# A change to a kernel

A Trainium2 kernel in Tile. Each change is traced through the code before it is run; then its result is given, and at the end why.

## The inputs

From the reference program:

~~~python
D_MODEL = 1024
BATCH = 1
SEQ = 1024
DEPTH = 1
DEC_BATCH = 1
DEC_SEQ = 32
PAST_LEN = 512
CHUNK = 64
RET_HEADS = 4
RET_DK = 128
RET_DV = 128
SB_HEADS = 8
SB_DH = 64
SB_BLOCK = 128
MIX_WIDTH = RET_HEADS * RET_DV + SB_HEADS * SB_DH
N_MEM = 256
MEM_HEADS = 4
MEM_DH = D_MODEL // MEM_HEADS
D_FF = 2816
CONV_W = 3
ROPE_BASE = 10000.0
LN_EPS = 1e-5
RMS_EPS = 1e-6
DN_ALPHA = (2.0 * DEPTH) ** 0.25
DN_BETA = (8.0 * DEPTH) ** -0.25
IN_SIZES = (RET_HEADS * RET_DK, RET_HEADS * RET_DK, RET_HEADS * RET_DV, RET_HEADS * RET_DV,
            SB_HEADS * SB_DH, SB_HEADS * SB_DH, SB_HEADS * SB_DH)
IN_WIDTH = sum(IN_SIZES)
IN_SPLITS = tuple(int(s) for s in np.cumsum(IN_SIZES)[:-1])
kernel_name = "retention_stickbreaking_hybrid_stream_step"
_first_inputs = setup_inputs
_narrow_inputs = setup_inputs
~~~

The reference program's inputs, by name, type and shape:

~~~text
x_prompt: float32 [1, 1024, 1024]
x_sample: float32 [1, 32, 1024]
cache_sb_k: float32 [1, 1, 8, 512, 64]
cache_sb_v: float32 [1, 1, 8, 512, 64]
state_ret: float32 [1, 1, 4, 128, 128]
state_ffn_conv: float32 [1, 1, 2, 5632]
cache_mem_k: float32 [1, 1, 4, 256, 256]
cache_mem_v: float32 [1, 1, 4, 256, 256]
mem_prompt: float32 [1, 256, 1024]
w_in: float32 [1, 1024, 3584]
w_o: float32 [1, 1024, 1024]
ln1_g: float32 [1, 1024]
ln1_b: float32 [1, 1024]
w_q_mem: float32 [1, 1024, 1024]
w_k_mem: float32 [1, 1024, 1024]
w_v_mem: float32 [1, 1024, 1024]
w_o_mem: float32 [1, 1024, 1024]
ln2_g: float32 [1, 1024]
ln2_b: float32 [1, 1024]
w_up: float32 [1, 1024, 5632]
conv_w: float32 [1, 3, 5632]
conv_b: float32 [1, 5632]
w_down: float32 [1, 2816, 1024]
ln3_g: float32 [1, 1024]
ln3_b: float32 [1, 1024]
~~~

## The kernel

This version passes the check below. Parts that the changes do not touch are left out, as marked.

~~~python
import math
from contextlib import ExitStack
import numpy as np
import concourse.bass as bass
import concourse.tile as tile
from concourse import mybir
from concourse._compat import with_exitstack
F32 = mybir.dt.float32
F32R = mybir.dt.float32r
AF = mybir.ActivationFunctionType
ALU = mybir.AluOpType
PSUM = bass.MemoryType.PSUM
D = 1024
KT = 8
NP = 1024
NS = 32
NT = NP + NS
NCH = 3
CWS = (384, 384, 288)
CO = (0, 384, 768)
RH = 4
SBH = 8
SDH = 64
PAST = 512
NMEM = 256
MH = 4
MDH = 256
DFF = 2816
NF = DFF // 128
LN_EPS = 1e-5
RMS_EPS = 1e-6
ALPHA = 2.0 ** 0.25
C_COS, C_SIN, C_QD, C_KD, C_MASK, C_INV, C_VAL, C_ID = 0, 576, 1152, 1156, 1160, 1288, 1320, 1352
C_W = 1480
GAMMA = [1.0 - 2.0 ** (-5.0 - h) for h in range(RH)]
# ... lines 36 to 58 left out
def trunk(ctx: ExitStack, tc: tile.TileContext, I, O):
    nc = tc.nc
    ET = ctx.enter_context
    dma = nc.sync.dma_start
    dma_out = nc.sync.dma_start
    def pool(name, space=None, side=None):
        kw = {"space": space} if space is not None else {}
        if side:
            kw["side"] = side
        return tc.tile_pool(name=name, bufs=1, reuse_waits="tile", **kw)
    dr = ET(tc.tile_pool(name="dr", bufs=1, space=bass.MemoryType.DRAM))
    qT_s = dr.tile([512, NT], F32, name="qT_s")
    mix_s = dr.tile([8, 128, KT, 128], F32, name="mix_s")
    mixs_s = dr.tile([128, KT, NS], F32, name="mixs_s")
    o_s = dr.tile([8, 128, KT, 128], F32, name="o_s")
    os_s = dr.tile([128, KT, NS], F32, name="os_s")
    x1_s = dr.tile([NT, D], F32, name="x1_s")
    x2_s = dr.tile([NT, D], F32, name="x2_s")
    cpool = ET(tc.tile_pool(name="cpool", bufs=1))
    wp = ET(tc.tile_pool(name="wp", bufs=9))
    rawp = ET(tc.tile_pool(name="rawp", bufs=4))
    xa = ET(tc.tile_pool(name="xa", bufs=1))
    ident = cpool.tile([128, 128], F32, name="ident")
    mhalf = cpool.tile([128, 1], F32, name="mhalf")
    nc.gpsimd.memset(mhalf, -0.5)
    def raw_tile(shape, name):
        return rawp.tile(shape, F32, name=name, tag="raw")
    def split(raw, hi, lo):
        nc.scalar.copy(hi, raw)
        nc.vector.tensor_tensor(out=lo, in0=raw, in1=hi.bitcast(F32), op=ALU.subtract)
    def load_w(src, shape, name):
        raw = raw_tile(shape, "r" + name)
        dma(out=raw, in_=src)
        hi = wp.tile(shape, F32R, name=name + "h", tag="w")
        lo = wp.tile(shape, F32R, name=name + "l", tag="w")
        split(raw, hi, lo)
        return hi, lo
    def rsqrt(out, var, eps):
        nc.gpsimd.tensor_scalar(out=out, in0=var, scalar1=eps, scalar2=None, op0=ALU.add)
        nc.gpsimd.tensor_tensor(out=out, in0=out, in1=mhalf[:out.shape[0]], op=ALU.pow)
    def mm(out, lhsT, rhs, start, stop):
        nc.tensor.matmul(out, lhsT, rhs, start=start, stop=stop)
    def activations(name):
        return [xa.tile([128, KT, 2, w], F32R, name=f"{name}{c}", tag=f"xc{c}") for c, w in enumerate(CWS)]
    def weave(main, side):
        tm, ts = sum(c for c, _ in main), sum(c for c, _ in side)
        side, dm, ds = list(side), 0.0, 0.0
        for c, f in main:
            f()
            dm += c
            while side and ds + 0.5 * side[0][0] <= dm / tm * ts:
                ds += side[0][0]
                side.pop(0)[1]()
        for _, f in side:
            f()
    PARTS = ((0, 3), (3, 6), (6, 8))
    def feat_chunk(acc, wh, wl, X, ks=(0, KT)):
        for k in range(*ks):
            xh, xl = X(k)
            mm(acc, wh[:, k], xh, k == 0, False)
            mm(acc, wh[:, k], xl, False, False)
            mm(acc, wl[:, k], xh, False, k == KT - 1)
    def chunk_of(XC, c):
        return lambda k: (XC[c][:, k, 0], XC[c][:, k, 1])
    def fold_sample(out, acc):
        nc.scalar.copy(out, acc[32:64, :out.shape[1]])
        nc.vector.tensor_tensor(out=out, in0=acc[0:32, :out.shape[1]], in1=out, op=ALU.add)
    PSM = ExitStack()
    ps = PSM.enter_context(pool("ps", PSUM))
    RP = ExitStack()
    rp_ = RP.enter_context(pool("rp", side="right"))
    SBP = ExitStack()
    sb = SBP.enter_context(pool("sb"))
    def acc_tile():
        return ps.tile([128, 512], F32, name="acc", tag="acc", bufs=2)
    def tr_tile():
        return ps.tile([128, 512], F32, name="tr", tag="tr", bufs=2)
    XC = activations("x")
    def load_x(c):
        for j in range(4):
            raw = raw_tile([128, 2, CWS[c]], f"rx{c}_{j}")
            dma(out=raw, in_=I[f"xT{c}"][:, 2 * j:2 * j + 2])
            split(raw, XC[c][:, 2 * j:2 * j + 2, 0], XC[c][:, 2 * j:2 * j + 2, 1])
    def qk_chunk(m, w, c):
        st = {}
        def part(p):
            if p == 0:
                st["acc"] = acc_tile()
            acc = st["acc"]
            feat_chunk(acc[:, :CWS[c]], w[m][0], w[m][1], chunk_of(XC, c), PARTS[p])
            if p == 2:
                ev = rp_.tile([128, 512], F32, name="ev", tag="ev", bufs=2)
                nc.scalar.copy(ev[:, :CWS[c]], acc[:, :CWS[c]])
                dst = qT_s if m < 4 else O["kT"]
                dma_out(out=dst[128 * (m % 4):128 * (m % 4) + 128, CO[c]:CO[c] + CWS[c]], in_=ev[:, :CWS[c]])
        return [(len(range(*PARTS[p])) * 3 * CWS[c] * 0.00042, lambda p=p: part(p)) for p in range(3)]
    first = {}
    first[0] = load_w(I["wqk"][0], [128, KT, 128], "wqk0")
    load_x(0)
    first[4] = load_w(I["wqk"][4], [128, KT, 128], "wqk4")
    first[1] = load_w(I["wqk"][1], [128, KT, 128], "wqk1")
    load_x(1)
    first[5] = load_w(I["wqk"][5], [128, KT, 128], "wqk5")
# ... lines 162 to 166 left out
    cst = rp_.tile([128, C_ID], F32, name="cst")
    dma(out=cst, in_=I["consts"][:, 0:C_ID])
    dma(out=ident, in_=I["consts"][:, C_ID:C_ID + 128])
    xs = rp_.tile([128, KT, 64], F32R, name="xs")
    nc.gpsimd.tensor_copy(out=xs.rearrange("p k (a b) -> p k a b", a=2), in_=XC[2][:, :, :, 256:288].bitcast(F32))
    def token_tile(acc, W, t, ks=(0, KT)):
        for k in range(*ks):
            wh, wl = (x[:, k % 2] for x in W[k // 2])
            if t < 8:
                xc, sl = XC[t // 3], slice(128 * (t % 3), 128 * (t % 3) + 128)
                mm(acc, xc[:, k, 0, sl], wh, k == 0, False)
                mm(acc, xc[:, k, 0, sl], wl, False, False)
                mm(acc, xc[:, k, 1, sl], wh, False, k == KT - 1)
            else:
                mm(acc[:64], xs[:, k], wh, k == 0, False)
                mm(acc[:64], xs[:, k], wl, False, k == KT - 1)
    Wv = [load_w(I["wv"][u], [128, 2, 512], f"wv{u}") for u in range(4)]
    for t in range(9):
        acc = acc_tile()
        token_tile(acc, Wv, t)
        n = 128 if t < 8 else NS
        ev = rp_.tile([128, 512], F32, name="ev", tag="ev", bufs=2)
# ... lines 189 to 193 left out
    def retention_weights(h):
        return [load_w(I["wret"][h, u], [128, 2, 512], f"wr{h}_{u}") for u in range(4)]
    RW, RS = {}, {}
    def retention_tile(h, t):
        n = 128 if t < 8 else NS
        st = {}
        def load():
            if t == 0:
                RW[h] = retention_weights(h)
        def part(p):
            if p == 0:
                st["acc"] = acc_tile()
            token_tile(st["acc"], RW[h], t, PARTS[p])
        def post():
            if t < 8:
                src = st["acc"]
            else:
                src = rp_.tile([128, 512], F32, name="ev", tag="ev", bufs=2)
# ... lines 212 to 214 left out
            ra = rp_.tile([128, 2, 2, 64], F32, name="ra", tag="ra", bufs=2)
            rb = rp_.tile([128, 2, 2, 64], F32, name="rb", tag="rb", bufs=1)
# ... lines 217 to 223 left out
            sg = rp_.tile([128, 128], F32, name="sg", tag="sg", bufs=2)
            nc.scalar.activation(sg[:n], src[:n, 384:512], AF.Sigmoid)
            vr = rp_.tile([128, 128], F32, name="vr", tag="vr", bufs=2)
# ... lines 227 to 232 left out
        def turn():
            tr = tr_tile()
            nc.tensor.transpose(tr[:, 0:n], st["q"], ident[:n, :n])
            nc.tensor.transpose(tr[:, 128:128 + n], st["k"], ident[:n, :n])
            qk = rp_.tile([128, 2, 128], F32, name="qk", tag="qk", bufs=2)
            nc.scalar.copy(qk[:, :, :n], tr[:, 0:256].rearrange("p (a b) -> p a b", a=2)[:, :, :n])
            st.update(qT=qk[:, 0, :n], kT=qk[:, 1, :n])
        def scores():
            rp = ps.tile([128, 512], F32, name="rps", tag="rps", bufs=1)
            mm(rp[:n, 0:n], st["kT"], st["qT"], True, True)
            sm = rp_.tile([128, 128], F32, name="sm", tag="sm", bufs=1)
            nc.vector.tensor_tensor(out=sm[:n, :n], in0=rp[:n, 0:n], in1=cst[:n, C_MASK:C_MASK + n], op=ALU.mult)
            st.update(rp=rp, sm=sm)
        def mix():
            if t == 0:
                S = None
            elif t < 8:
                S = RS[h]
            else:
                S = rp_.tile([128, 128], F32, name="S", tag="S", bufs=3)
# ... lines 253 to 258 left out
            sq = rp_.tile([128, 128], F32, name="sq", tag="sq", bufs=1)
            ss = rp_.tile([128, 1], F32, name="ss", tag="ss", bufs=2)
# ... lines 261 to 263 left out
            S_new = rp_.tile([128, 128], F32, name="S", tag="S", bufs=3)
# ... lines 265 to 275 left out
        def store():
            tr2 = tr_tile()
            nc.tensor.transpose(tr2[:, 0:n], st["sg"][:n], ident[:n, :n])
            ro = rp_.tile([128, 128], F32, name="ro", tag="ro", bufs=2)
            nc.scalar.copy(ro[:, :n], tr2[:, 0:n])
            dma_out(out=mix_s[t, :, h] if t < 8 else mixs_s[:, h], in_=ro[:, :n])
        return dict(load=load, part=part, post=post, turn=turn, scores=scores, mix=mix, store=store, n=n)
    def retention_steps(tiles):
        T = [retention_tile(h, t) for h, t in tiles]
        N = len(T)
# ... lines 286 to 312 left out
    def z_tile():
        return ps.tile([128, 512], F32, name="z", tag="z", bufs=2)
    def pv_tile():
        return ps.tile([128, 512], F32, name="pv", tag="pv", bufs=1)
    def fold_o(pv, e, w):
        ot = sb.tile([128, 256], F32, name="ot", tag="ot", bufs=2)
        sl = slice(64 * e, 64 * e + 64)
        nc.scalar.copy(ot[sl, :w], pv[64:128, :w])
        nc.vector.tensor_tensor(out=ot[sl, :w], in0=pv[0:64, :w], in1=ot[sl, :w], op=ALU.add)
        return ot[sl, :w]
    def dup_load(raw, src):
        dma(out=raw[0:64], in_=src)
        dma(out=raw[64:128], in_=src)
    def stick_head(hd):
        m, e = hd // 2, hd % 2
        rows = slice(64 * hd, 64 * hd + 64)
        H, F, AT = {}, {}, {}
        def prepare():
# ... lines 331 to 336 left out
            q = sb.tile([128, NP], F32R, name="sq_", tag="sbq", bufs=2)
            nc.scalar.copy(q, qr)
            nc.vector.tensor_tensor(out=q[64:128], in0=qr[64:128], in1=q[64:128].bitcast(F32), op=ALU.subtract)
            kh = sb.tile([128, 1088], F32R, name="kh", tag="kst", bufs=3)
            kl = sb.tile([128, 1088], F32R, name="kl", tag="kst", bufs=3)
            split(kr, kh[:, :NP], kl[:, :NP])
            v = sb.tile([128, 10, 128], F32R, name="v", tag="sbv", bufs=2)
            split(vr, v[:, 0:8, 0:64], v[:, 0:8, 64:128])
            H.update(q=q, kh=kh, kl=kl, v=v)
        def score(i):
# ... lines 347 to 350 left out
            f = sb.tile([128, NP], F32, name="f", tag="f", bufs=2)
            b = sb.tile([128, NP], F32, name="b", tag="b", bufs=2)
# ... lines 353 to 369 left out
        def turn(i, g):
            half = i % 2
            if half == 0 and g == 0:
                for gg in range((i + 5) // 4):
                    AT[gg] = tuple(sb.tile([128, 4, 256], F32R, name=x, tag="at", bufs=4) for x in ("ath", "atl"))
                jz = i + 1
                for x in AT[jz // 4]:
                    nc.gpsimd.memset(x[:, jz % 4, 0:128].bitcast(F32), 0.0)
            j0, j1 = 4 * g, min(4 * g + 4, i + 1)
            tr = tr_tile()
            for j in range(j0, j1):
                nc.tensor.transpose(tr[:, 128 * (j - j0):128 * (j - j0) + 128], F[i][:, 128 * j:128 * j + 128], ident)
            src = tr[:, :128 * (j1 - j0)].rearrange("p (a b) -> p a b", b=128)
            ah, al = AT[g]
            dsl = slice(128 * half, 128 * half + 128)
            split(src, ah[:, 0:j1 - j0, dsl], al[:, 0:j1 - j0, dsl])
        def value(i):
            pv = pv_tile()
            for j in range(i + 1):
                ah, al = AT[j // 4]
                mm(pv[:, :256], H["v"][:, j], ah[:, j % 4], j == 0, False)
                mm(pv[:, :256], H["v"][:, j], al[:, j % 4], False, j == i)
            o = fold_o(pv, e, 256)
            dma_out(out=mix_s[i - 1:i + 1, 64 * e:64 * e + 64, 4 + m].rearrange("t p c -> p t c"),
                    in_=o.rearrange("p (t c) -> p t c", t=2))
# ... lines 395 to 401 left out
    NK = PAST + NS
    def stick_sample(m):
        H = {}
        def prepare():
# ... lines 406 to 410 left out
            qr = sb.tile([128, 2, NS], F32, name="qrs", tag="qrs", bufs=1)
# ... lines 412 to 416 left out
            kh = sb.tile([128, 2, NK], F32R, name="kh", tag="kst", bufs=3)
            kl = sb.tile([128, 2, NK], F32R, name="kl", tag="kst", bufs=3)
            split(kr, kh, kl)
            v = sb.tile([128, 5, 2, 128], F32R, name="v", tag="sbv", bufs=2)
            split(vr[:, 0:4], v[:, 0:4, :, 0:64], v[:, 0:4, :, 64:128])
            split(vr[:NS, 4], v[:NS, 4, :, 0:64], v[:NS, 4, :, 64:128])
            q = sb.tile([128, 2, 64], F32R, name="qs", tag="qs", bufs=1)
# ... lines 424 to 429 left out
        def score():
            q, kh, kl = H["q"], H["kh"], H["kl"]
            f = sb.tile([128, NP], F32, name="f", tag="f", bufs=2)
            b = sb.tile([128, NP], F32, name="b", tag="b", bufs=2)
# ... lines 434 to 446 left out
        def turn():
            b = H["b"]
            tr = tr_tile()
            ah = sb.tile([128, 5, 64], F32R, name="ath", tag="at", bufs=4)
            al = sb.tile([128, 5, 64], F32R, name="atl", tag="at", bufs=4)
            for j in range(5):
                cw = 128 if j < 4 else NS
                nc.tensor.transpose(tr[:cw, 64 * j:64 * j + 64], b[:64, 128 * j:128 * j + cw], ident[:64, :64])
            split(tr[:, 0:256].rearrange("p (a b) -> p a b", b=64), ah[:, 0:4], al[:, 0:4])
            split(tr[:NS, 256:320], ah[:NS, 4], al[:NS, 4])
            H.update(ah=ah, al=al)
        def value():
            v, ah, al = H["v"], H["ah"], H["al"]
            for e in range(2):
                pv = pv_tile()
                for j in range(5):
                    n = 128 if j < 4 else NS
                    mm(pv[:, :NS], v[:n, j, e], ah[:n, j, 32 * e:32 * e + 32], j == 0, False)
                    mm(pv[:, :NS], v[:n, j, e], al[:n, j, 32 * e:32 * e + 32], False, j == 4)
                o = fold_o(pv, e, NS)
                dma_out(out=mixs_s[64 * e:64 * e + 64, 4 + m], in_=o)
        return (2.0, prepare), [((2.5, score), [(2.0, turn), (2.0, value)])]
    def stick_steps():
# ... lines 470 to 473 left out
        pending = []
        for n, (_, blocks) in enumerate(jobs):
            for i, (score, rest) in enumerate(blocks):
                out.append(score)
                out += pending
                pending = rest
                if i == max(0, len(blocks) - 4) and n + 1 < len(jobs):
                    out.append(jobs[n + 1][0])
        return out + pending
    QW = {}
    def load_qk(m):
        QW[m] = load_w(I["wqk"][m], [128, KT, 128], f"wqk{m}")
    main = []
    for m in (2, 6, 3, 7):
        main.append((0.01, lambda m=m: load_qk(m)))
        for c in range(NCH):
            main += qk_chunk(m, QW, c)
    ret = retention_steps([(h, t) for h in range(RH) for t in range(9)])
    NEND = 3 * 31
    weave(main + ret[:NEND], stick_steps())
    SBP.close()
    a8 = ET(tc.tile_pool(name="a8", bufs=8, reuse_waits="tile"))
    def load_wo(src, name, n_w=0):
        W = []
        for k in range(KT):
            if k >= KT - n_w:
                W.append(load_w(src[128 * k:128 * k + 128], [128, D], f"{name}{k}"))
                continue
            raw = raw_tile([128, D], f"r{name}{k}")
            dma(out=raw, in_=src[128 * k:128 * k + 128])
            w = a8.tile([128, 2, D], F32R, name=f"{name}{k}", tag="a8")
            split(raw, w[:, 0], w[:, 1])
            W.append((w[:, 0], w[:, 1]))
        return W
    WO = load_wo(I["wo"], "wo")
    for _, f in ret[NEND:]:
# ... lines 510 to 512 left out
    def layer_norm(p, r, n, g, b, out, g_eng=None, b_eng=None):
        st = p.tile([128, 2, 6], F32, name="st", tag="st", bufs=3)
        for s in range(2):
            nc.vector.bn_stats(out=st[:n, s], in_=r[:n, 512 * s:512 * s + 512])
        mv = p.tile([128, 2], F32, name="mv", tag="mv", bufs=3)
        nc.vector.bn_aggr(out=mv[:n], in_=st[:n])
        rs = p.tile([128, 2], F32, name="rs", tag="rs", bufs=3)
        rsqrt(rs[:n, 0:1], mv[:n, 1:2], LN_EPS)
        nc.vector.scalar_tensor_tensor(out=rs[:n, 1:2], in0=mv[:n, 0:1], scalar=-1.0, in1=rs[:n, 0:1],
                                       op0=ALU.mult, op1=ALU.mult)
        nc.scalar.activation(r[:n], r[:n], AF.Identity, scale=rs[:n, 0:1], bias=rs[:n, 1:2])
        (g_eng or nc.vector).tensor_tensor(out=r[:n], in0=r[:n], in1=g[:n], op=ALU.mult)
        (b_eng or nc.vector).tensor_tensor(out=out[:n], in0=r[:n], in1=b[:n], op=ALU.add)
    def load_gb(t, i):
        for j, nm in enumerate(("g", "b")):
            dma(out=t[:, j], in_=I[f"ln{i}_{nm}"].partition_broadcast(128))
        return t[:, 0], t[:, 1]
    def out_proj(p, psp, W, src, src_s, resid, lni, XT, x_out, m_slot):
        g, b = load_gb(p.tile([128, 2, D], F32, name="gb"), lni)
        for t in range(9):
            n = 128 if t < 8 else NS
            rows = slice(128 * t, 128 * t + n)
            mr = raw_tile([128, KT, n], f"mr{lni}_{t}")
            dma(out=mr, in_=src[t] if t < 8 else src_s)
            xr = raw_tile([128, D], f"xr{lni}_{t}")
            dma(out=xr[:n], in_=resid[rows])
            mh, ml, both = m_slot(n)
            split(mr, mh, ml)
            r = p.tile([128, D], F32, name="r", tag="r", bufs=3)
            for s in range(2):
                cs = slice(512 * s, 512 * s + 512)
                acc = psp.tile([128, 512], F32, name="acc", tag="acc2", bufs=4)
                for k in range(KT):
                    wh, wl = W[k]
                    if t < 8:
                        mm(acc, mh[:, k], wh[:, cs], k == 0, False)
                        mm(acc, mh[:, k], wl[:, cs], False, False)
                        mm(acc, ml[:, k], wh[:, cs], False, k == KT - 1)
                    else:
                        mm(acc[:64], both[:, k], wh[:, cs], k == 0, False)
                        mm(acc[:64], both[:, k], wl[:, cs], False, k == KT - 1)
                if t < 8:
                    nc.vector.scalar_tensor_tensor(out=r[:, cs], in0=xr[:, cs], scalar=ALPHA, in1=acc,
                                                   op0=ALU.mult, op1=ALU.add)
                else:
                    fold_sample(r[:NS, cs], acc)
                    nc.vector.scalar_tensor_tensor(out=r[:NS, cs], in0=xr[:NS, cs], scalar=ALPHA, in1=r[:NS, cs],
                                                   op0=ALU.mult, op1=ALU.add)
            layer_norm(p, r, n, g, b, r)
            dma_out(out=x_out[rows], in_=r[:n])
            off = 128 * (t % 3) if t < 8 else 256
            dst = XT[min(t // 3, 2)]
            for gq in range(2):
                tr = psp.tile([128, 4, 128], F32, name="trx", tag="trx", bufs=2)
                for j in range(4):
                    k = 4 * gq + j
                    nc.tensor.transpose(tr[:, j, :n], r[:n, 128 * k:128 * k + 128], ident[:n, :n])
                ks = slice(4 * gq, 4 * gq + 4)
                split(tr[:, :, :n], dst[:, ks, 0, off:off + n], dst[:, ks, 1, off:off + n])
    def w_slots(n):
        if n == 128:
            return tuple(wp.tile([128, KT, 128], F32R, name=x, tag="w") for x in ("mh", "ml")) + (None,)
        both = wp.tile([128, KT, 64], F32R, name="ms", tag="w")
        return both[:, :, 0:32], both[:, :, 32:64], both
    def a8_slots(n):
        if n == 128:
            x = a8.tile([128, 2, KT, 128], F32R, name="mhl", tag="a8")
            return x[:, 0], x[:, 1], None
        both = a8.tile([128, KT, 64], F32R, name="ms", tag="a8")
        return both[:, :, 0:32], both[:, :, 32:64], both
    X1 = activations("x1")
    with pool("p2", side="right") as p2, pool("ps2", PSUM) as ps2:
        out_proj(p2, ps2, WO, mix_s, mixs_s, I["x"], 1, X1, x1_s, w_slots)
    MT = [load_w(I["memT"][g], [128, 4, NMEM], f"mt{g}") for g in range(2)]
    def mem_t(k):
        return MT[k // 4][0][:, k % 4], MT[k // 4][1][:, k % 4]
    P3 = ExitStack()
    p3 = P3.enter_context(pool("p3", side="right"))
    ps3 = P3.enter_context(pool("ps3", PSUM))
    def kv_store(acc, dst_h, dst_l, out):
        ev = p3.tile([128, 256], F32, name="ev3", tag="ev3", bufs=2)
        nc.scalar.copy(ev, acc)
        nc.vector.tensor_copy(out=dst_h, in_=ev)
        nc.vector.tensor_tensor(out=dst_l, in0=ev, in1=dst_h.bitcast(F32), op=ALU.subtract)
        dma_out(out=out, in_=ev)
    def acc3():
        return ps3.tile([128, 512], F32, name="acc3", tag="acc3", bufs=3)
    def memory_kv(h):
        kv = a8.tile([128, 2, 4, 256], F32R, name="kv", tag="a8")
        for d in range(2):
            m = 2 * h + d
            wh, wl = load_w(I["wkm"][m], [128, KT, 128], f"wkm{m}")
            acc = acc3()
            feat_chunk(acc[:, :NMEM], wh, wl, mem_t)
            kv_store(acc[:, :NMEM], kv[:, 0, d], kv[:, 1, d], O["mkT"][128 * m:128 * m + 128])
        accs = [acc3(), acc3()]
        for u in range(2):
            wh, wl = load_w(I["wvm"][h, u], [128, 4, 256], f"wvm{h}_{u}")
            for t in range(2):
                for j in range(4):
                    k = 4 * u + j
                    mh, ml = (x[:, 128 * t:128 * t + 128] for x in mem_t(k))
                    mm(accs[t][:, :256], mh, wh[:, j], k == 0, False)
                    mm(accs[t][:, :256], mh, wl[:, j], False, False)
                    mm(accs[t][:, :256], ml, wh[:, j], False, k == KT - 1)
        for t in range(2):
            kv_store(accs[t][:, :256], kv[:, 0, 2 + t], kv[:, 1, 2 + t],
                     O["mv"][128 * t:128 * t + 128, MDH * h:MDH * h + MDH])
        return kv
    def cached_kv(h):
        raw = raw_tile([128, 4, 256], f"ckv{h}")
        dma(out=raw[:, 0:2], in_=I["cmk"][h])
        dma(out=raw[:, 2:4], in_=I["cmv"][h].rearrange("(t p) d -> p t d", p=128))
        kv = a8.tile([128, 2, 4, 256], F32R, name="kvs", tag="a8")
        split(raw, kv[:, 0], kv[:, 1])
        return kv
    def memory_head(h, Q, kv, blk):
        tiles = (2 * blk, 2 * blk + 1) if blk < 4 else (8,)
        w = 256 if blk < 4 else NS
        pT = p3.tile([128, 2, 2, 256], F32R, name="pT", tag="pT", bufs=2)
        for ti, t in enumerate(tiles):
            n = 128 if t < 8 else NS
            cs = slice(128 * t, 128 * t + n)
            sc = ps3.tile([128, 256], F32, name="sc", tag="sc", bufs=2)
            for d in range(2):
                mm(sc[:n], Q[d][:, 0, cs], kv[:, 0, d], d == 0, False)
                mm(sc[:n], Q[d][:, 0, cs], kv[:, 1, d], False, False)
                mm(sc[:n], Q[d][:, 1, cs], kv[:, 0, d], False, d == 1)
            mx = p3.tile([128, 1], F32, name="mx", tag="mx", bufs=3)
            nc.vector.reduce_max(out=mx[:n], in_=sc[:n], axis=mybir.AxisListType.X)
            nc.vector.tensor_scalar(out=mx[:n], in0=mx[:n], scalar1=-0.0625, scalar2=None, op0=ALU.mult)
            ex = p3.tile([128, 256], F32, name="ex", tag="ex", bufs=3)
            sm = p3.tile([128, 1], F32, name="sm3", tag="sm3", bufs=3)
            nc.scalar.activation(ex[:n], sc[:n], AF.Exp, scale=0.0625, bias=mx[:n], accum_out=sm[:n])
            nc.vector.reciprocal(out=sm[:n], in_=sm[:n])
            nc.vector.tensor_scalar(out=ex[:n], in0=ex[:n], scalar1=sm[:n], scalar2=None, op0=ALU.mult)
            tr = ps3.tile([128, 2, 128], F32, name="tr3", tag="tr3", bufs=2)
            for j in range(2):
                nc.tensor.transpose(tr[:, j, :n], ex[:n, 128 * j:128 * j + 128], ident[:n, :n])
            split(tr[:, :, :n], pT[:, 0, :, 128 * ti:128 * ti + n], pT[:, 1, :, 128 * ti:128 * ti + n])
        ot = p3.tile([128, 2, 256], F32, name="ot3", tag="ot3", bufs=2)
        ov = ps3.tile([128, 2, 256], F32, name="ov", tag="ov", bufs=1)
        for m in range(2):
            ms = slice(128 * m, 128 * m + 128)
            for j in range(2):
                mm(ov[:, m, :w], kv[:, 0, 2 + j, ms], pT[:, 0, j, :w], j == 0, False)
                mm(ov[:, m, :w], kv[:, 0, 2 + j, ms], pT[:, 1, j, :w], False, False)
                mm(ov[:, m, :w], kv[:, 1, 2 + j, ms], pT[:, 0, j, :w], False, j == 1)
        nc.scalar.copy(ot[:, :, :w], ov[:, :, :w])
        for m in range(2):
            if blk < 4:
                dma_out(out=o_s[2 * blk:2 * blk + 2, :, 2 * h + m].rearrange("t p c -> p t c"),
                        in_=ot[:, m].rearrange("p (t c) -> p t c", t=2))
            else:
                dma_out(out=os_s[:, 2 * h + m], in_=ot[:, m, :w])
    for h in range(MH):
        kv = memory_kv(h)
        Q = []
        for m in (2 * h, 2 * h + 1):
            wh, wl = load_w(I["wqm"][m], [128, KT, 128], f"wqm{m}")
            q = a8.tile([128, 2, NT], F32R, name="qm", tag="a8")
            for c in range(NCH):
                sl = slice(CO[c], CO[c] + CWS[c])
                acc = acc3()
                feat_chunk(acc[:, :CWS[c]], wh, wl, chunk_of(X1, c))
                split(acc[:, :CWS[c]], q[:, 0, sl], q[:, 1, sl])
            Q.append(q)
        memory_head(h, Q, cached_kv(h), 4)
        for blk in range(4):
            memory_head(h, Q, kv, blk)
    P3.close()
    WM = load_wo(I["wom"], "wom", n_w=3)
    X2 = activations("x2")
    with pool("p3b", side="right") as p3b, pool("ps3b", PSUM) as ps3b:
        out_proj(p3b, ps3b, WM, o_s, os_s, x1_s, 2, X2, x2_s, a8_slots)
    p4 = ET(pool("p4", side="right"))
    ps4 = ET(pool("ps4", PSUM))
    UW = NT + 4
    HW = NT + 2
    cw = p4.tile([128, 2 * NF, 4], F32, name="cw")
    dma(out=cw, in_=I["conv"])
    cstate = p4.tile([128, 2 * NF, 2], F32, name="cstate")
    dma(out=cstate, in_=I["cstate"])
    cout = p4.tile([128, 2 * NF, 4], F32, name="cout")
    ACC = [a8.tile([128, 2, D], F32, name=f"accd{i}", tag="a8") for i in range(5)]
    def conv_half(m):
        wh, wl = load_w(I["wup"][m], [128, KT, 128], f"wup{m}")
        u = p4.tile([128, UW], F32, name="u", tag="u", bufs=2)
        nc.gpsimd.memset(u[:, 0:2], 0.0)
        nc.gpsimd.tensor_copy(out=u[:, NP + 2:NP + 4], in_=cstate[:, m])
        for c in range(NCH):
            acc = ps4.tile([128, 512], F32, name="acc4", tag="acc4", bufs=4)
            feat_chunk(acc[:, :CWS[c]], wh, wl, chunk_of(X2, c))
            np_ = min(CWS[c], NP - CO[c])
            nc.scalar.copy(u[:, 2 + CO[c]:2 + CO[c] + np_], acc[:, :np_])
            if c == 2:
                nc.scalar.copy(u[:, NP + 4:UW], acc[:, np_:CWS[c]])
        nc.gpsimd.tensor_copy(out=cout[:, m, 0:2], in_=u[:, NP:NP + 2])
        nc.gpsimd.tensor_copy(out=cout[:, m, 2:4], in_=u[:, UW - 2:UW])
        cv = p4.tile([128, HW], F32, name="cv", tag="cv", bufs=2)
        nc.vector.tensor_scalar(out=cv, in0=u[:, 2:UW], scalar1=cw[:, m, 2:3], scalar2=cw[:, m, 3:4],
                                op0=ALU.mult, op1=ALU.add)
        nc.vector.scalar_tensor_tensor(out=cv, in0=u[:, 1:UW - 1], scalar=cw[:, m, 1:2], in1=cv,
                                       op0=ALU.mult, op1=ALU.add)
        nc.vector.scalar_tensor_tensor(out=cv, in0=u[:, 0:UW - 2], scalar=cw[:, m, 0:1], in1=cv,
                                       op0=ALU.mult, op1=ALU.add)
        return cv
    for grp in range(NF // 2):
        H, HS, WD = [], [], []
        for i in (2 * grp, 2 * grp + 1):
            ca = conv_half(i)
            nc.scalar.activation(ca, ca, AF.Silu)
            cg = conv_half(NF + i)
            nc.vector.tensor_tensor(out=ca, in0=ca, in1=cg, op=ALU.mult)
            hid = a8.tile([128, 2, NP], F32R, name="hid", tag="a8")
            hs = p4.tile([128, 64], F32R, name="hs", tag="hs", bufs=2)
            split(ca[:, :NP], hid[:, 0], hid[:, 1])
            split(ca[:, NP + 2:HW], hs[:, 0:32], hs[:, 32:64])
            H.append(hid)
            HS.append(hs)
            WD.append(load_w(I["wdown"][128 * i:128 * i + 128], [128, D], f"wd{i}"))
        for t in range(9):
            n = 128 if t < 8 else NS
            dn = ps4.tile([128, 2, 512], F32, name="dn", tag="dn", bufs=2)
            for s in range(2):
                cs = slice(512 * s, 512 * s + 512)
                for i in range(2):
                    wh, wl = WD[i]
                    if t < 8:
                        ts_ = slice(128 * t, 128 * t + 128)
                        mm(dn[:, s], H[i][:, 0, ts_], wh[:, cs], i == 0, False)
                        mm(dn[:, s], H[i][:, 0, ts_], wl[:, cs], False, False)
                        mm(dn[:, s], H[i][:, 1, ts_], wh[:, cs], False, i == 1)
                    else:
                        mm(dn[:64, s], HS[i], wh[:, cs], i == 0, False)
                        mm(dn[:64, s], HS[i], wl[:, cs], False, i == 1)
            a = ACC[t // 2][:n, t % 2]
            dnf = dn.rearrange("p a b -> p (a b)")
            if grp == 0:
                xr = raw_tile([128, D], f"x2r{t}")
                dma(out=xr[:n], in_=x2_s[128 * t:128 * t + n])
                nc.vector.scalar_tensor_tensor(out=a, in0=xr[:n], scalar=ALPHA, in1=dnf[:n], op0=ALU.mult, op1=ALU.add)
            else:
                nc.vector.tensor_tensor(out=a, in0=dnf[:n], in1=a, op=ALU.add)
            if t == 8:
                fs = p4.tile([128, D], F32, name="fs", tag="cv", bufs=2)
                nc.scalar.copy(fs[:NS], dnf[32:64])
                nc.vector.tensor_tensor(out=a, in0=a, in1=fs[:NS], op=ALU.add)
    dma_out(out=O["cout"], in_=cout)
    g3, b3 = load_gb(a8.tile([128, 2, D], F32, name="gb3", tag="a8"), 3)
    for t in range(9):
        n = 128 if t < 8 else NS
        a = ACC[t // 2][:, t % 2]
        layer_norm(p4, a, n, g3, b3, a, g_eng=nc.gpsimd if t % 2 else nc.vector,
                   b_eng=nc.vector if t % 2 else nc.gpsimd)
        dma_out(out=O["y"][128 * t:128 * t + n], in_=a[:n])
OUTS = {"y": (NT, D), "kT": (512, NT), "v": (NT, 512), "st_p": (RH, 128, 128), "st_s": (RH, 128, 128),
        "cout": (128, 2 * NF, 4), "mkT": (D, NMEM), "mv": (NMEM, D)}
def lay_out(i):
    a = {k: np.asarray(v) for k, v in i.items()}
# ... lines 773 to 775 left out
    def kblocks(w, kk, nb):
        K, N = w.shape
        return c(w.reshape(K // (128 * kk), kk, 128, N // nb, nb).transpose(3, 0, 2, 1, 4))
    def mtiles(w):
        return kblocks(w, 8, 128)[:, 0]
    r = w_in[:, :2048].reshape(D, 4, RH, 128).transpose(0, 2, 1, 3).reshape(D, 2048)
    ck = a["cache_sb_k"][0, 0].reshape(4, 2, PAST, SDH)
    cv = a["cache_sb_v"][0, 0].reshape(4, 2, 4, 128, SDH)
    cmk = a["cache_mem_k"][0, 0]
    conv = np.concatenate([a["conv_w"][0], a["conv_b"]], 0)
    return {
        "consts": constants(),
        "x": x,
        **{f"xT{j}": c(x.T[:, CO[j]:CO[j] + CWS[j]].reshape(KT, 128, CWS[j]).transpose(1, 0, 2)) for j in range(NCH)},
        "wv": kblocks(w_in[:, 3072:], 2, 512)[0],
        "wqk": mtiles(w_in[:, 2048:3072]),
        "wret": kblocks(r, 2, 512),
        "ck": c(ck.transpose(0, 3, 1, 2)),
        "cv": c(cv.transpose(0, 3, 2, 1, 4).reshape(4, 128, 4, 128)),
        "state_ret": c(a["state_ret"][0, 0]),
        "memT": c(a["mem_prompt"][0].T.reshape(2, 4, 128, NMEM).transpose(0, 2, 1, 3)),
        "wkm": mtiles(a["w_k_mem"][0]),
        "wvm": kblocks(a["w_v_mem"][0], 4, 256),
        "wo": c(a["w_o"][0]),
        "wqm": mtiles(a["w_q_mem"][0]),
        "cmk": c(cmk.transpose(0, 2, 1).reshape(MH, 2, 128, NMEM).transpose(0, 2, 1, 3)),
        "cmv": c(a["cache_mem_v"][0, 0]),
        "wom": c(a["w_o_mem"][0]),
        "wup": mtiles(a["w_up"][0]),
        "wdown": c(a["w_down"][0]),
        "conv": c(conv.reshape(4, 2 * NF, 128).transpose(2, 1, 0)),
        "cstate": c(a["state_ffn_conv"][0, 0].reshape(2, 2 * NF, 128).transpose(2, 1, 0)),
        **{f"ln{j}_{s}": c(a[f"ln{j}_{s}"][0]) for j in (1, 2, 3) for s in "gb"},
    }
def gather(r):
    c = np.ascontiguousarray
    kT = r["kT"].reshape(SBH, SDH, NT).transpose(0, 2, 1)
    v = r["v"].reshape(NT, SBH, SDH).transpose(1, 0, 2)
    co = r["cout"].transpose(2, 1, 0).reshape(4, 2 * DFF)
    mk = r["mkT"].reshape(MH, MDH, NMEM).transpose(0, 2, 1)
    mv = r["mv"].reshape(NMEM, MH, MDH).transpose(1, 0, 2)
    out = (r["y"][None, :NP], r["y"][None, NP:], kT[None, None, :, :NP], v[None, None, :, :NP],
           r["st_p"][None, None], co[None, None, :2], mk[None, None], mv[None, None],
           kT[None, None, :, NP:], v[None, None, :, NP:], r["st_s"][None, None], co[None, None, 2:])
    return tuple(c(o) for o in out)
def build(nc, arrays):
    I = {k: nc.dram_tensor("in_" + k, v.shape, F32, kind="ExternalInput").ap() for k, v in arrays.items()}
    O = {k: nc.dram_tensor("out_" + k, s, F32, kind="ExternalOutput").ap() for k, s in OUTS.items()}
    with tile.TileContext(nc) as tc:
        trunk(tc, I, O)
def kernel(**inputs):
    import concourse.bacc as bacc
    from concourse.bass_utils import run_bass_kernel_spmd
    nc = bacc.Bacc("TRN2", target_bir_lowering=False, num_devices=1)
    arrays = lay_out(inputs)
    build(nc, arrays)
    r = run_bass_kernel_spmd(nc, [{"in_" + k: v for k, v in arrays.items()}], core_ids=[0])
    return gather({k: r.results[0]["out_" + k] for k in OUTS})
~~~

## The check

Each version is built for the chip and then run in the instruction-level simulator with its race detector on. The run must end, and the outputs must be finite and agree with the reference within bounds. A version can fail by a data race, a semaphore race, a deadlock, NaN or inf, wrong values, a read of memory that it has not written, or a refusal by the build. The simulator fills memory that was never written with NaN and refuses most reads of bytes that still belong to an earlier tile. Tile gives a tile its slot at its first write; tiles of one tag take their slots in the order in which the code first writes them, while other ready work may be reordered; a deadlock over slots is found when the kernel is built.

## Change 1, to the kernel above

~~~diff
--- before.py
+++ after.py
@@ -529,7 +529,18 @@
         return t[:, 0], t[:, 1]
     def out_proj(p, psp, W, src, src_s, resid, lni, XT, x_out, m_slot):
         g, b = load_gb(p.tile([128, 2, D], F32, name="gb"), lni)
-        for t in range(9):
+        def transposes(t, n, r):
+            off = 128 * (t % 3) if t < 8 else 256
+            dst = XT[min(t // 3, 2)]
+            for gq in range(2):
+                tr = psp.tile([128, 4, 128], F32, name="trx", tag="trx", bufs=2)
+                for j in range(4):
+                    k = 4 * gq + j
+                    nc.tensor.transpose(tr[:, j, :n], r[:n, 128 * k:128 * k + 128], ident[:n, :n])
+                ks = slice(4 * gq, 4 * gq + 4)
+                split(tr[:, :, :n], dst[:, ks, 0, off:off + n], dst[:, ks, 1, off:off + n])
+        pending = None
+        for t in (0, 1, 2, 3, 4, 5, 8, 6, 7):
             n = 128 if t < 8 else NS
             rows = slice(128 * t, 128 * t + n)
             mr = raw_tile([128, KT, n], f"mr{lni}_{t}")
@@ -558,17 +569,12 @@
                     fold_sample(r[:NS, cs], acc)
                     nc.vector.scalar_tensor_tensor(out=r[:NS, cs], in0=xr[:NS, cs], scalar=ALPHA, in1=r[:NS, cs],
                                                    op0=ALU.mult, op1=ALU.add)
+            if pending:
+                transposes(*pending)
             layer_norm(p, r, n, g, b, r)
             dma_out(out=x_out[rows], in_=r[:n])
-            off = 128 * (t % 3) if t < 8 else 256
-            dst = XT[min(t // 3, 2)]
-            for gq in range(2):
-                tr = psp.tile([128, 4, 128], F32, name="trx", tag="trx", bufs=2)
-                for j in range(4):
-                    k = 4 * gq + j
-                    nc.tensor.transpose(tr[:, j, :n], r[:n, 128 * k:128 * k + 128], ident[:n, :n])
-                ks = slice(4 * gq, 4 * gq + 4)
-                split(tr[:, :, :n], dst[:, ks, 0, off:off + n], dst[:, ks, 1, off:off + n])
+            pending = (t, n, r)
+        transposes(*pending)
     def w_slots(n):
         if n == 128:
             return tuple(wp.tile([128, KT, 128], F32R, name=x, tag="w") for x in ("mh", "ml")) + (None,)
@@ -596,17 +602,22 @@
         nc.vector.tensor_tensor(out=dst_l, in0=ev, in1=dst_h.bitcast(F32), op=ALU.subtract)
         dma_out(out=out, in_=ev)
     def acc3():
-        return ps3.tile([128, 512], F32, name="acc3", tag="acc3", bufs=3)
+        return ps3.tile([128, 512], F32, name="acc3", tag="acc3", bufs=2)
     def memory_kv(h):
-        kv = a8.tile([128, 2, 4, 256], F32R, name="kv", tag="a8")
-        for d in range(2):
+        st = {}
+        def keys(d):
+            if d == 0:
+                st["kv"] = KV[h] = a8.tile([128, 2, 4, 256], F32R, name="kv", tag="a8")
+            kv = st["kv"]
             m = 2 * h + d
             wh, wl = load_w(I["wkm"][m], [128, KT, 128], f"wkm{m}")
             acc = acc3()
             feat_chunk(acc[:, :NMEM], wh, wl, mem_t)
             kv_store(acc[:, :NMEM], kv[:, 0, d], kv[:, 1, d], O["mkT"][128 * m:128 * m + 128])
-        accs = [acc3(), acc3()]
-        for u in range(2):
+        def values(u):
+            if u == 0:
+                st["accs"] = [acc3(), acc3()]
+            accs, kv = st["accs"], st["kv"]
             wh, wl = load_w(I["wvm"][h, u], [128, 4, 256], f"wvm{h}_{u}")
             for t in range(2):
                 for j in range(4):
@@ -615,10 +626,10 @@
                     mm(accs[t][:, :256], mh, wh[:, j], k == 0, False)
                     mm(accs[t][:, :256], mh, wl[:, j], False, False)
                     mm(accs[t][:, :256], ml, wh[:, j], False, k == KT - 1)
-        for t in range(2):
-            kv_store(accs[t][:, :256], kv[:, 0, 2 + t], kv[:, 1, 2 + t],
-                     O["mv"][128 * t:128 * t + 128, MDH * h:MDH * h + MDH])
-        return kv
+                if u == 1:
+                    kv_store(accs[t][:, :256], kv[:, 0, 2 + t], kv[:, 1, 2 + t],
+                             O["mv"][128 * t:128 * t + 128, MDH * h:MDH * h + MDH])
+        return [(2.6, lambda: keys(0)), (2.6, lambda: keys(1)), (2.6, lambda: values(0)), (2.6, lambda: values(1))]
     def cached_kv(h):
         raw = raw_tile([128, 4, 256], f"ckv{h}")
         dma(out=raw[:, 0:2], in_=I["cmk"][h])
@@ -626,18 +637,35 @@
         kv = a8.tile([128, 2, 4, 256], F32R, name="kvs", tag="a8")
         split(raw, kv[:, 0], kv[:, 1])
         return kv
-    def memory_head(h, Q, kv, blk):
-        tiles = (2 * blk, 2 * blk + 1) if blk < 4 else (8,)
-        w = 256 if blk < 4 else NS
-        pT = p3.tile([128, 2, 2, 256], F32R, name="pT", tag="pT", bufs=2)
-        for ti, t in enumerate(tiles):
+    KV, KVS, QM, WQ = {}, {}, {}, {}
+    def q_chunk(h, c):
+        def half(d):
+            if c == 0:
+                WQ[h, d] = load_w(I["wqm"][2 * h + d], [128, KT, 128], f"wqm{h}_{d}")
+                QM[h, d] = a8.tile([128, 2, NT], F32R, name="qm", tag="a8")
+            sl = slice(CO[c], CO[c] + CWS[c])
+            acc = acc3()
+            feat_chunk(acc[:, :CWS[c]], *WQ[h, d], chunk_of(X1, c))
+            split(acc[:, :CWS[c]], QM[h, d][:, 0, sl], QM[h, d][:, 1, sl])
+        return [(3.9, lambda: half(0)), (3.9, lambda: half(1))]
+    def memory_steps(h, tiles):
+        sample = tiles[0] == 8
+        w = NS if sample else 128 * len(tiles)
+        T, st = {}, {}
+        def scores(ti):
+            t = tiles[ti]
             n = 128 if t < 8 else NS
+            if ti == 0:
+                st["kv"] = KVS[h] if sample else KV[h]
+                st["pT"] = p3.tile([128, 2, 2, 384], F32R, name="pT", tag="pT", bufs=2)
+            kv = st["kv"]
             cs = slice(128 * t, 128 * t + n)
             sc = ps3.tile([128, 256], F32, name="sc", tag="sc", bufs=2)
             for d in range(2):
-                mm(sc[:n], Q[d][:, 0, cs], kv[:, 0, d], d == 0, False)
-                mm(sc[:n], Q[d][:, 0, cs], kv[:, 1, d], False, False)
-                mm(sc[:n], Q[d][:, 1, cs], kv[:, 0, d], False, d == 1)
+                q = QM[h, d]
+                mm(sc[:n], q[:, 0, cs], kv[:, 0, d], d == 0, False)
+                mm(sc[:n], q[:, 0, cs], kv[:, 1, d], False, False)
+                mm(sc[:n], q[:, 1, cs], kv[:, 0, d], False, d == 1)
             mx = p3.tile([128, 1], F32, name="mx", tag="mx", bufs=3)
             nc.vector.reduce_max(out=mx[:n], in_=sc[:n], axis=mybir.AxisListType.X)
             nc.vector.tensor_scalar(out=mx[:n], in0=mx[:n], scalar1=-0.0625, scalar2=None, op0=ALU.mult)
@@ -646,40 +674,56 @@
             nc.scalar.activation(ex[:n], sc[:n], AF.Exp, scale=0.0625, bias=mx[:n], accum_out=sm[:n])
             nc.vector.reciprocal(out=sm[:n], in_=sm[:n])
             nc.vector.tensor_scalar(out=ex[:n], in0=ex[:n], scalar1=sm[:n], scalar2=None, op0=ALU.mult)
+            T[ti] = ex
+        def turn(ti):
+            n = 128 if tiles[ti] < 8 else NS
+            pT = st["pT"]
             tr = ps3.tile([128, 2, 128], F32, name="tr3", tag="tr3", bufs=2)
             for j in range(2):
-                nc.tensor.transpose(tr[:, j, :n], ex[:n, 128 * j:128 * j + 128], ident[:n, :n])
+                nc.tensor.transpose(tr[:, j, :n], T[ti][:n, 128 * j:128 * j + 128], ident[:n, :n])
             split(tr[:, :, :n], pT[:, 0, :, 128 * ti:128 * ti + n], pT[:, 1, :, 128 * ti:128 * ti + n])
-        ot = p3.tile([128, 2, 256], F32, name="ot3", tag="ot3", bufs=2)
-        ov = ps3.tile([128, 2, 256], F32, name="ov", tag="ov", bufs=1)
-        for m in range(2):
+        def values(m):
+            kv, pT = st["kv"], st["pT"]
+            if m == 0:
+                st["ot"] = p3.tile([128, 2, 384], F32, name="ot3", tag="ot3", bufs=1)
+            ot = st["ot"]
+            ov = ps3.tile([128, 384], F32, name="ov", tag="ov", bufs=2)
             ms = slice(128 * m, 128 * m + 128)
             for j in range(2):
-                mm(ov[:, m, :w], kv[:, 0, 2 + j, ms], pT[:, 0, j, :w], j == 0, False)
-                mm(ov[:, m, :w], kv[:, 0, 2 + j, ms], pT[:, 1, j, :w], False, False)
-                mm(ov[:, m, :w], kv[:, 1, 2 + j, ms], pT[:, 0, j, :w], False, j == 1)
-        nc.scalar.copy(ot[:, :, :w], ov[:, :, :w])
-        for m in range(2):
-            if blk < 4:
-                dma_out(out=o_s[2 * blk:2 * blk + 2, :, 2 * h + m].rearrange("t p c -> p t c"),
-                        in_=ot[:, m].rearrange("p (t c) -> p t c", t=2))
+                mm(ov[:, :w], kv[:, 0, 2 + j, ms], pT[:, 0, j, :w], j == 0, False)
+                mm(ov[:, :w], kv[:, 0, 2 + j, ms], pT[:, 1, j, :w], False, False)
+                mm(ov[:, :w], kv[:, 1, 2 + j, ms], pT[:, 0, j, :w], False, j == 1)
+            nc.scalar.copy(ot[:, m, :w], ov[:, :w])
+            if sample:
+                dma_out(out=os_s[:, 2 * h + m], in_=ot[:, m, :w])
             else:
-                dma_out(out=os_s[:, 2 * h + m], in_=ot[:, m, :w])
+                dma_out(out=o_s[tiles[0]:tiles[-1] + 1, :, 2 * h + m].rearrange("t p c -> p t c"),
+                        in_=ot[:, m, :w].rearrange("p (t c) -> p t c", c=128))
+        return ([(0.65, lambda i=i: scores(i)) for i in range(len(tiles))],
+                [(0.25, lambda i=i: turn(i)) for i in range(len(tiles))],
+                [(0.003 * w, lambda m=m: values(m)) for m in range(2)])
+    def cache_step(h):
+        KVS[h] = cached_kv(h)
+    def attention_of(h, c):
+        if c < 2:
+            sc, tu, va = memory_steps(h, (3 * c, 3 * c + 1, 3 * c + 2))
+            return [sc[0], sc[1], tu[0], sc[2], tu[1], tu[2]] + va
+        s0, t0, v0 = memory_steps(h, (8,))
+        sc, tu, va = memory_steps(h, (6, 7))
+        return [(0.1, lambda: cache_step(h)), sc[0], s0[0], tu[0], sc[1], t0[0], tu[1]] + v0 + va
+    MKV = [memory_kv(h) for h in range(MH)]
+    for _, f in MKV[0]:
+        f()
+    side = []
     for h in range(MH):
-        kv = memory_kv(h)
-        Q = []
-        for m in (2 * h, 2 * h + 1):
-            wh, wl = load_w(I["wqm"][m], [128, KT, 128], f"wqm{m}")
-            q = a8.tile([128, 2, NT], F32R, name="qm", tag="a8")
-            for c in range(NCH):
-                sl = slice(CO[c], CO[c] + CWS[c])
-                acc = acc3()
-                feat_chunk(acc[:, :CWS[c]], wh, wl, chunk_of(X1, c))
-                split(acc[:, :CWS[c]], q[:, 0, sl], q[:, 1, sl])
-            Q.append(q)
-        memory_head(h, Q, cached_kv(h), 4)
-        for blk in range(4):
-            memory_head(h, Q, kv, blk)
+        for c in range(NCH):
+            main = q_chunk(h, c)
+            if c < 2 and h + 1 < MH:
+                main += MKV[h + 1][2 * c:2 * c + 2]
+            weave(main, side)
+            side = attention_of(h, c)
+    for _, f in side:
+        f()
     P3.close()
     WM = load_wo(I["wom"], "wom", n_w=3)
     X2 = activations("x2")
@@ -717,54 +761,69 @@
         nc.vector.scalar_tensor_tensor(out=cv, in0=u[:, 0:UW - 2], scalar=cw[:, m, 0:1], in1=cv,
                                        op0=ALU.mult, op1=ALU.add)
         return cv
-    for grp in range(NF // 2):
-        H, HS, WD = [], [], []
-        for i in (2 * grp, 2 * grp + 1):
-            ca = conv_half(i)
-            nc.scalar.activation(ca, ca, AF.Silu)
-            cg = conv_half(NF + i)
-            nc.vector.tensor_tensor(out=ca, in0=ca, in1=cg, op=ALU.mult)
+    HID, WD = {}, {}
+    def gate(i, ca):
+        nc.scalar.activation(ca, ca, AF.Silu)
+    def hidden(i, ca, cg):
+        nc.vector.tensor_tensor(out=ca, in0=ca, in1=cg, op=ALU.mult)
+        if i < NF - 1:
             hid = a8.tile([128, 2, NP], F32R, name="hid", tag="a8")
-            hs = p4.tile([128, 64], F32R, name="hs", tag="hs", bufs=2)
-            split(ca[:, :NP], hid[:, 0], hid[:, 1])
-            split(ca[:, NP + 2:HW], hs[:, 0:32], hs[:, 32:64])
-            H.append(hid)
-            HS.append(hs)
-            WD.append(load_w(I["wdown"][128 * i:128 * i + 128], [128, D], f"wd{i}"))
-        for t in range(9):
-            n = 128 if t < 8 else NS
-            dn = ps4.tile([128, 2, 512], F32, name="dn", tag="dn", bufs=2)
-            for s in range(2):
-                cs = slice(512 * s, 512 * s + 512)
-                for i in range(2):
-                    wh, wl = WD[i]
-                    if t < 8:
-                        ts_ = slice(128 * t, 128 * t + 128)
-                        mm(dn[:, s], H[i][:, 0, ts_], wh[:, cs], i == 0, False)
-                        mm(dn[:, s], H[i][:, 0, ts_], wl[:, cs], False, False)
-                        mm(dn[:, s], H[i][:, 1, ts_], wh[:, cs], False, i == 1)
-                    else:
-                        mm(dn[:64, s], HS[i], wh[:, cs], i == 0, False)
-                        mm(dn[:64, s], HS[i], wl[:, cs], False, i == 1)
-            a = ACC[t // 2][:n, t % 2]
-            dnf = dn.rearrange("p a b -> p (a b)")
-            if grp == 0:
-                xr = raw_tile([128, D], f"x2r{t}")
-                dma(out=xr[:n], in_=x2_s[128 * t:128 * t + n])
-                nc.vector.scalar_tensor_tensor(out=a, in0=xr[:n], scalar=ALPHA, in1=dnf[:n], op0=ALU.mult, op1=ALU.add)
-            else:
-                nc.vector.tensor_tensor(out=a, in0=dnf[:n], in1=a, op=ALU.add)
-            if t == 8:
-                fs = p4.tile([128, D], F32, name="fs", tag="cv", bufs=2)
-                nc.scalar.copy(fs[:NS], dnf[32:64])
-                nc.vector.tensor_tensor(out=a, in0=a, in1=fs[:NS], op=ALU.add)
+        else:
+            hid = xa.tile([128, 2, NP], F32R, name="hid", tag="xc0")
+        hs = p4.tile([128, 64], F32R, name="hs", tag="hs", bufs=4)
+        split(ca[:, :NP], hid[:, 0], hid[:, 1])
+        split(ca[:, NP + 2:HW], hs[:, 0:32], hs[:, 32:64])
+        HID[i] = (hid, hs)
+    def down(tiles, t, first):
+        n = 128 if t < 8 else NS
+        dn = ps4.tile([128, 2, 512], F32, name="dn", tag="dn", bufs=2)
+        for s in range(2):
+            cs = slice(512 * s, 512 * s + 512)
+            for i in tiles:
+                wh, wl = WD[i]
+                hid, hs = HID[i]
+                if t < 8:
+                    ts_ = slice(128 * t, 128 * t + 128)
+                    mm(dn[:, s], hid[:, 0, ts_], wh[:, cs], i == tiles[0], False)
+                    mm(dn[:, s], hid[:, 0, ts_], wl[:, cs], False, False)
+                    mm(dn[:, s], hid[:, 1, ts_], wh[:, cs], False, i == tiles[-1])
+                else:
+                    mm(dn[:64, s], hs, wh[:, cs], i == tiles[0], False)
+                    mm(dn[:64, s], hs, wl[:, cs], False, i == tiles[-1])
+        a = ACC[t // 2][:n, t % 2]
+        dnf = dn.rearrange("p a b -> p (a b)")
+        if first:
+            xr = raw_tile([128, D], f"x2r{t}")
+            dma(out=xr[:n], in_=x2_s[128 * t:128 * t + n])
+            nc.vector.scalar_tensor_tensor(out=a, in0=xr[:n], scalar=ALPHA, in1=dnf[:n], op0=ALU.mult, op1=ALU.add)
+        else:
+            nc.vector.tensor_tensor(out=a, in0=dnf[:n], in1=a, op=ALU.add)
+        if t == 8:
+            fs = p4.tile([128, D], F32, name="fs", tag="cv", bufs=2)
+            nc.scalar.copy(fs[:NS], dnf[32:64])
+            nc.vector.tensor_tensor(out=a, in0=a, in1=fs[:NS], op=ALU.add)
+    def load_wd(i):
+        WD[i] = load_w(I["wdown"][128 * i:128 * i + 128], [128, D], f"wd{i}")
+    pending = None
+    for i in range(NF):
+        ca = conv_half(i)
+        gate(i, ca)
+        if pending:
+            for t in range(9):
+                down(pending, t, pending[0] == 0)
+            pending = None
+        cg = conv_half(NF + i)
+        hidden(i, ca, cg)
+        load_wd(i)
+        if i % 2 and i < NF - 3:
+            pending = (i - 1, i)
     dma_out(out=O["cout"], in_=cout)
-    g3, b3 = load_gb(a8.tile([128, 2, D], F32, name="gb3", tag="a8"), 3)
-    for t in range(9):
+    g3, b3 = load_gb(xa.tile([128, 2, D], F32, name="gb3", tag="xc1"), 3)
+    for t in (8, 0, 1, 2, 3, 4, 5, 6, 7):
         n = 128 if t < 8 else NS
+        down(tuple(range(NF - 4, NF)), t, False)
         a = ACC[t // 2][:, t % 2]
-        layer_norm(p4, a, n, g3, b3, a, g_eng=nc.gpsimd if t % 2 else nc.vector,
-                   b_eng=nc.vector if t % 2 else nc.gpsimd)
+        layer_norm(p4, a, n, g3, b3, a)
         dma_out(out=O["y"][128 * t:128 * t + n], in_=a[:n])
 OUTS = {"y": (NT, D), "kT": (512, NT), "v": (NT, 512), "st_p": (RH, 128, 128), "st_s": (RH, 128, 128),
         "cout": (128, 2 * NF, 4), "mkT": (D, NMEM), "mv": (NMEM, D)}
~~~

### Trace

1. The hunks, in order.
- `out_proj`: transposes of tile t issued during the next tile; order 0-5, 8, 6, 7; tags `r` (3), `trx`.
- `acc3` bufs 3 to 2.
- `memory_kv` cut into four steps; `accs` held between `values(0)` and `values(1)`; tags `a8` (8), `w` (9).
- `q_chunk`, `memory_steps`: `pT` and `ot` 384 wide, `ot3` bufs 1, `ov` [128,384] bufs 2; blocks of 3 tiles, (6,7), (8,).
- Driver: `weave(main, side)` per (h, c).
- FFN: `down` deferred; `hs` bufs 4; last `hid` on tag `xc0`; last four tiles in one group.
- `gb3` on tag `xc1`; final `down` and `layer_norm` per t.

2. `out_proj`. Is `r` of the pending tile still live? `pending = (t, n, r)` follows `layer_norm`, so two `r` are live of 3. t=8 gives off 256, `XT[2]`, n=32, columns 256:288; t=6, 7 give 0:128, 128:256. `transposes(*pending)` after the loop covers t=7. All 288 columns are written.

3. PSUM of `ps3`: acc3 2, sc 2, tr3 2, ov 2 (1536 B each, one bank) = 8 banks. Each `ov` holds one group, started by `j == 0`, 384 columns at most. It fits exactly.

4. Does `acc3` with 2 slots cycle? Order: c=0: half0, half1, keys0, keys1; c=1: half0, half1, values0, values1. `accs` take both slots from values0 until the `kv_store` in values1. Side steps woven between use sc, tr3, ov only. The next `acc3()` comes after values1, so each slot's readers precede the request.

5. Do side steps read names already made? `attention_of(h, c)` runs during the next main. c=0 reads columns 0:384, c=1 384:768, c=2 768:1056, each written by `q_chunk(h, c)` one round earlier. `KVS[h]` is set by the first step, before `s0[0]`. `KV[h]` values are stored in round (h-1, 1), `KV[0]` up front. In c=2 `pT` tiles are first written in `tu[0]` and `t0[0]`, two slots; `ot` of v0 is finished by its DMAs before `va` writes. `ex` live count is at most 2 of 3.

6. `a8` in the memory phase. Requests in order: KV0, QM00, QM01, KV1, then in round (1,0) QM10, KVS0, QM11, KV2: eight, after the WO tiles have been read. placeholder Peak live count stays at 8 or below.

7. `w` in the memory phase: MT holds 4 until values1 of head 3, WQ[h] holds 4 through c=2, so 8 of 9 are held at round (0,0) after half1. `keys(0)` for head 1 then calls `load_w`, which needs hi and lo: 10 slots. Before the change only MT (4) plus one pair were live.

8. Can a slot free itself? Round (0,0): `main = q_chunk(0,0) + MKV[1][0:2]`. half(0) writes WQ[0,0] hi, lo; half(1) writes WQ[0,1] hi, lo. The `wkm`/`wvm` pairs of `MKV[0]` are released. Then `wh, wl = load_w(I["wkm"][2], ...)`: hi takes the ninth slot, lo waits. WQ[0,d] is read by `feat_chunk(acc[:, :CWS[c]], *WQ[h, d], chunk_of(X1, c))` for c=1 and c=2, later in program order. MT is read by every later `keys` and `values`. The lo slot therefore needs the matmuls of `q_chunk(0,1)` and `q_chunk(0,2)` half(0) to run first.

9. Can those be moved ahead? They write `acc3` tiles, and tiles of one tag are first written in code order. The `acc` of keys(0) is first written by `mm(acc, wh[:, k], xh, k == 0, False)`, which needs only hi, so it takes a slot; its third matmul reads `wl` and blocks, and the slot stays held until `kv_store`. The next `acc3` tile in order is that of keys(1), whose first matmul needs `wkm3` hi, a `w` tile written after `wkm2` lo in tag order. So keys(1)'s `acc` is never first written, the `acc` of `q_chunk(0,1)` half(0) cannot be, WQ[0,0] is never released, and `wkm2` lo never gets a slot. `wkm2` hi is itself released only after its last read in keys(0)'s matmuls, which comes behind `wl` ones. The cycle closes: lo slot, WQ release, acc3 order, `wkm3` hi, lo slot.

10. Count check against the passing code. `wp` has `bufs=9`; `MT = [load_w(...) for g in range(2)]` is 2 pairs, 4 tiles, all tag "w". `mem_t(k)` reads both pairs for k 0..7. WQ: 2 pairs, loaded only `if c == 0`. 4 + 4 + 2 = 10 > 9. The `mh`/`ml` tiles of `w_slots` are finished and do not alter the count. No tile among the nine has its last reader before the blocked write.

11. FFN, briefly. `w`: after i=1, WD0, WD1 hold 4, `wup` pairs 2 more. At the end, pending is last set at i=17 (17 < 19) and flushed at i=18; WD18..20 hold 6, `wup` for i=21 takes 2, giving 8; after those release WD21 gives 8. Fits in 9. `a8`: ACC 5 plus hid 18, 19, 20 is 8; hid 21 goes to `xc0` (8 KiB in a 24 KiB slot) after the last read of X2[0] in `conv_half(43)`. At i=0, 1 the hids precede ACC's first writes, 7 in all. `hs` 18..21 is 4 of 4.

12. Tag `cv` (2 slots). At i=2, `ca` is live, `down(.., 8, ..)` takes `fs` in the second slot and releases it, then `cg` takes it. `cg` of i=1 was released in `hidden`. Two suffice. `gb3` on `xc1` is 8 KiB after X2[1]'s last read. Groups: (0,1) with first true, up to (16,17), then 18..21: all 22 tiles once. Dropping `g_eng`/`b_eng` puts both ops on VectorE, SBUF operands from partition 0.

13. SBUF of `p3`: `pT` grows from 2×4 KiB to 2×6 KiB, `ot3` falls from 4 KiB to 3 KiB, net 3 KiB; in `p4`, `hs` adds 512 B. The lifetimes of the earlier pools rest partly on left-out lines, and the total is not formed. In this phase `rp` and `sb` space is free, so growth is small beside it.

14. Weighing. The arithmetic and indexing of the new steps hold. The one fault certain on every schedule is the `w` tag in round (0,0): ten tiles wanted from nine slots, with reordering barred by the first-write order of `acc3` and `w`. A deadlock over slots is found at build, before any simulation. The forecast is a deadlock.

Verdict before the run: it deadlocks (chance of passing: 5 in 100).

### Result

The version deadlocked.

~~~text
DeadlockException: Deadlock detected!
Tile wkm2l_7335 (needed by I-7337, InstTensorTensor from kernel.py::88) is waiting for a slot of tag 'w' of pool 'wp' (bufs=9); all of that tag's slots are held by mt0h_7102, mt0l_7103, mt1h_7108, mt1l_7109, wkm2h_7334, wqm0_0h_7265, wqm0_0l_7266, wqm0_1h_7299, wqm0_1l_7300.
Tile rwqm1_0_7744 (needed by I-7745, InstDMACopy from kernel.py::91) is waiting for a slot of tag 'raw' of pool 'rawp' (bufs=4); all of that tag's slots are held by rwkm2_7332, rwkm3_7368, rwvm1_0_7521, rwvm1_1_7561.
If the tiles on a line above must be live at the same time, raise bufs= for their tag or give some of them another tag.
  line 890, in kernel: build(nc, arrays)
  line 883, in build: with tile.TileContext(nc) as tc:
~~~

## Trying a fix

Steps 7 to 10 found it: `wkm2l_7335` is the tenth `w` tile beside four `mt` tiles, four `wqm0` tiles and `wkm2h_7334`, with `bufs=9`. The `raw` line follows from it. The repair moves all `MKV[h + 1]` steps after the last reads of `WQ`.

~~~diff
--- before.py
+++ after.py
@@ -719,6 +719,6 @@
         for c in range(NCH):
             main = q_chunk(h, c)
-            if c < 2 and h + 1 < MH:
-                main += MKV[h + 1][2 * c:2 * c + 2]
+            if c == NCH - 1 and h + 1 < MH:
+                main += MKV[h + 1]
             weave(main, side)
             side = attention_of(h, c)
~~~

In code order `w` now peaks at four `MT` plus four `WQ` tiles; each `wkm` or `wvm` pair follows the last `q_chunk` of its head. The request order on `a8` is unchanged, `KV[h + 1]` is complete before its attention, and no space is added. `values` still takes both `acc3` slots with no other `acc3` request between. The remaining risk is a fault in `out_proj` or the FFN that the deadlock hid. Chance of passing: 85 in 100.

The patched version passed the check.

The run confirms that the deadlock is gone and that the check finds no second fault in the patched version; the version was not run on a chip. The patch cures the fault but gives up spreading `memory_kv` over c=0 and c=1. "follows the last `q_chunk` of its head" is false: `MKV[h + 1]` follows head h's, and `MKV[0]` precede all. Reloading each `WQ` pair in each chunk instead would leave 4 + 2 tiles in code order; this was not run.

## Why change 1 failed

The deciding rule is Tile's order of first writes within a tag: a held slot can come free only if none of its remaining readers waits for the blocked tile, be it through data or through the first-write order of any tag. Here the reads that release `WQ` write `acc3` tiles that come after those of `keys(0)` and `keys(1)`, and the first write of the `keys(1)` tile waits behind `wkm2` lo. Before the change each `wkm`, `wvm` or `wqm` pair was finished before the next was needed, so with the four `MT` tiles 6 slots sufficed in code order in this phase.

On a chip. The build stops while the instructions are being ordered, so no program exists and nothing reaches a chip.

The trace in hindsight. Steps 7 to 10 decided it and hold. The trace did not foresee the "raw" line, which follows from the same wait. Step 13's "`rp` and `sb` space is free" rests on left-out lines for `rp`; only `SBP.close()` is printed. For `sb` it is false: `a8`, opened on the same side just after `SBP.close()`, is in use with its eight slots in this phase. The patched version leaves `out_proj`, the tile sizes and the FFN of the change as they were, so steps 2, 3, 11 and 12 fit the passing check. The rounds that steps 4 and 5 give for `keys` and `values` moved to c=2; step 6's request order did not change.

To carry over. When a change interleaves steps so that tiles loaded once (`if c == 0`) stay live across other loads of the same tag, count the live tiles at each new request against `bufs`, long-lived ones included. If the count exceeds `bufs`, check whether any holder's last reader can run before the blocked write, given the first-write order of every tag involved.
